# A change to a kernel

A Trainium2 kernel in raw Bass for eight cores. Each change is traced through the code before it is run; then its result is given, and at the end why.

## The inputs

From the reference program:

~~~python
D_MODEL = 2048
BATCH = 1
SEQ = 256
DEPTH = 1
GRID_W = 64
NA_HEADS = 16
NA_HEAD_DIM = 64
NA_WIDTH = NA_HEADS * NA_HEAD_DIM
NA_WIN_R = 8
NA_WIN_C = 16
GLA_HEADS = 4
GLA_DK = D_MODEL // (2 * GLA_HEADS)
GLA_DV = D_MODEL // GLA_HEADS
GLA_K = GLA_HEADS * GLA_DK
GLA_V = GLA_HEADS * GLA_DV
GLA_GATE_RANK = 16
GLA_TAU = 16.0
GLA_CHUNK = 64
PEER_HEADS = 8
PEER_NKEYS = 128
PEER_N = PEER_NKEYS * PEER_NKEYS
PEER_DKEY = 256
PEER_TOPK = 16
PEER_BLOCK = 128
PLE_DIM = 256
LN_EPS = 1e-5
DEEPNORM_ALPHA = (2.0 * DEPTH) ** 0.25
DEEPNORM_BETA = (8.0 * DEPTH) ** -0.25
IN_SPLITS = (NA_WIDTH, NA_WIDTH, NA_WIDTH, GLA_K, GLA_K, GLA_V, GLA_V, GLA_GATE_RANK, GLA_GATE_RANK, D_MODEL, D_MODEL)
IN_WIDTH = sum(IN_SPLITS)
IN_SPLIT_POINTS = tuple(int(c) for c in np.cumsum(IN_SPLITS)[:-1])
kernel_name = 'hybrid_natten_gla_peer_encoder'
_drawn_inputs = setup_inputs
def setup_inputs(seed: int = 0) -> dict:
    key = jax.random.key(seed)
    ks = jax.random.split(key, 25)
    def nrm(k, shape, scale):
        return jax.random.normal(k, shape, jnp.float32) * scale
    L, D = DEPTH, D_MODEL
    return {
        'x': nrm(ks[0], (BATCH, SEQ, D), 1.0),
        'p': nrm(ks[1], (L, BATCH, SEQ, PLE_DIM), 1.0),
        'ln_emb_g': 1.0 + nrm(ks[2], (D,), 0.02),
        'ln_emb_b': nrm(ks[3], (D,), 0.02),
        'w_in': nrm(ks[4], (L, D, IN_WIDTH), D ** -0.5),
        'b_in': nrm(ks[5], (L, IN_WIDTH), 0.01),
        'na_rpb': nrm(ks[6], (L, NA_HEADS, 2 * NA_WIN_R - 1, 2 * NA_WIN_C - 1), 0.1),
        'gla_gk_up_f': nrm(ks[7], (L, GLA_GATE_RANK, GLA_K), GLA_GATE_RANK ** -0.5),
        'gla_gk_bias_f': nrm(ks[8], (L, GLA_K), 0.01),
        'gla_gk_up_b': nrm(ks[9], (L, GLA_GATE_RANK, GLA_K), GLA_GATE_RANK ** -0.5),
        'gla_gk_bias_b': nrm(ks[10], (L, GLA_K), 0.01),
        'gla_norm_g': 1.0 + nrm(ks[11], (L, GLA_DV), 0.02),
        'w_proj_a': nrm(ks[12], (L, NA_WIDTH, D), NA_WIDTH ** -0.5),
        'w_proj_b': nrm(ks[13], (L, GLA_V, D), GLA_V ** -0.5),
        'w_out': nrm(ks[14], (L, D, D), DEEPNORM_BETA * D ** -0.5),
        'ln_a_g': 1.0 + nrm(ks[15], (L, D), 0.02),
        'ln_a_b': nrm(ks[16], (L, D), 0.02),
        'peer_wq': nrm(ks[17], (L, D, PEER_HEADS * PEER_DKEY), D ** -0.5),
        'peer_sub_keys': nrm(ks[18], (L, PEER_HEADS, 2, PEER_NKEYS, PEER_DKEY // 2), (PEER_DKEY // 2) ** -0.5),
        'peer_u': nrm(ks[19], (L, PEER_N, D), D ** -0.5),
        'peer_v': nrm(ks[20], (L, PEER_N, D), DEEPNORM_BETA),
        'w_ple': nrm(ks[21], (L, PLE_DIM, D), DEEPNORM_BETA * PLE_DIM ** -0.5),
        'w_ple_gate': nrm(ks[22], (L, D, D), D ** -0.5),
        'ln_b_g': 1.0 + nrm(ks[23], (L, D), 0.02),
        'ln_b_b': nrm(ks[24], (L, D), 0.02),
    }
def setup_inputs(seed=0):
    import zlib
    import numpy as np
    out = dict(_drawn_inputs(seed))
    spreads = {}
    factors = {'b_in': 2.969,
     'na_rpb': 2.956,
     'gla_gk_bias_f': 8.0,
     'gla_gk_bias_b': 8.0,
     'gla_norm_g': 3.68,
     'ln_b_g': 2.88,
     'ln_b_b': 2.837}
    for name, (base, spread) in spreads.items():
        noise = np.random.default_rng([zlib.crc32(name.encode()), seed]).standard_normal(out[name].shape)
        drawn = base * np.exp(spread * noise) if base else spread * noise
        out[name] = jnp.asarray(drawn.astype(out[name].dtype))
    for name, factor in factors.items():
        out[name] = (out[name] * factor).astype(out[name].dtype)
    return out
~~~

## The kernel

This version passes the check below. Parts that the changes do not touch are left out, as marked.

~~~python
from contextlib import ExitStack
import concourse.bass as bass
from concourse import mybir
CORES = 8
P = 128
D = 2048
T = 256
OWN = T // CORES
KC = D // P
FOLD = P // OWN
FW = D // FOLD
BLOCKS = T // P
NA_HEADS, NA_DIM, GRID_W, WIN_R, WIN_C = 16, 64, 64, 8, 16
NA_W = NA_HEADS * NA_DIM
GLA_HEADS, DK, DV, RANK, TAU = 4, 256, 512, 16, 16.0
GLA_K = GLA_HEADS * DK
KB = GLA_K // P
PEER_HEADS, NKEYS, TOPK = 8, 128, 16
HP = 2 * PEER_HEADS
SLOTS = PEER_HEADS * TOPK * OWN // P
# ... lines 21 to 25 left out
DECAY_W = T + OWN
# ... lines 27 to 33 left out
C_LR = C_GG + D
C_GA = C_LR + 2 * RANK
C_GB = C_GA + D
RING = 9
# ... lines 38 to 56 left out
    for at, tile in ((2, ("rank", 0)), (4, ("up", 0)), (8, ("up", 1))):
        order.insert(at, tile)
    return order
STREAM = _stream()
AT = {tile: n for n, tile in enumerate(STREAM)}
DONE = {m: AT[m, n - 1] + 1 for m, n in TILES_OF.items()}
GATHERS = len(STREAM)
ROWS_RING = 6
LIGHT = SPREAD + LATE + ("y",)
LIGHT_AT = {m: n for n, m in enumerate(LIGHT)}
LIGHT_BANK = {m: 4 + n % 2 for n, m in enumerate(LIGHT)}
SHORT = ([f"decay{n}" for n in range(2 * KB)] +
# ... lines 69 to 73 left out
SHORT_AT = {name: n for n, name in enumerate(SHORT)}
FOLDED = ["a_g", "a_b", "b_g", "b_b", "norm", "gg", "ga", "gb", "gv", "q"]
K_IDENT = 0
K_GROUP = K_IDENT + P
K_SAME = K_GROUP + P
# ... lines 79 to 85 stand in the diff
V_NK = V_GK + KB
V_NV = V_NK + KB
V_RANK = V_NV + KB
V_COLS = V_RANK + 1
class Line:
    def __init__(self, eng, sem, nop=False):
        self.eng, self.sem, self.n, self.nop = eng, sem, 0, nop
    def step(self, ins):
        self.n += 1
        ins.then_inc(self.sem, 1)
        self.eng.wait_ge(self.sem, self.n)
        if self.nop:
# ... lines 98 to 104 stand in the diff
            return ctx.enter_context(nc.sbuf_tensor(name, [P, cols], dt))
        def sem(name):
            return ctx.enter_context(nc.semaphore(name))
        ring = sb("weight_ring", RING * TILE)
        const = sb("constants", K_COLS)
        vec = sb("vector_table", V_COLS)
        fold = sb("folded_tables", 3 * FW)
        xn = sb("x_normed", BLOCKS * D)
        h_t = sb("h_features", KC * T)
        logs = sb("decay_logs", 2 * BLOCKS * GLA_K)
        decay = sb("decays", 2 * KB * DECAY_W)
        k_t = sb("keys_by_feature", KB * T)
# ... lines 117 to 127 left out
        h_own = sb("h_own", FW)
        silu = sb("gla_gate", FW)
        sig_a = sb("sig_a", FW)
        sig_b = sb("sig_b", FW)
        tmp = sb("folded_tmp", FW)
        cur = sb("folded_sum", FW)
        h2 = sb("h2_own", FW)
        rest = sb("residual2", FW)
        t_a = sb("transposed_a", FW)
        t_b = sb("transposed_b", FW)
        p_own = sb("p_t_own", PLE // P * OWN)
        ones = sb("ones", P)
        eps = sb("eps", 1)
        w_sel = sb("expert_weight_sel", SLOTS * OWN)
        ln_st = sb("norm_stats", BLOCKS * 4 * 6)
        ln_mv = sb("norm_mean_var", 2 * BLOCKS)
        ln_sd = sb("norm_std", 2 * BLOCKS)
        ln_shift = sb("norm_shift", 1)
        small = sb("small", 32)
# ... lines 147 to 152 stand in the diff
        logs_abs = decay[:, 0:2 * BLOCKS * GLA_K]
        att_h = decay[:, 0:KC * P]
        na_v = logs[:, 0:NA_W + FAR_V]
        na_s = logs[:, 2 * NA_W:2 * NA_W + 4 * NEAR]
        na_pt = logs[:, 3 * NA_W:3 * NA_W + 5 * P]
        key_t = xn[:, 0:HP * NKEYS]
        rows = xn[:, D:2 * D]
        scores = h_t[:, 0:4 * NKEYS]
        score_rest = h_t[:, 512:1024]
        pairs = h_t[:, 1024:1536]
        pair_rest = h_t[:, 1536:2048]
        match = h_t[:, 2048:2560]
        top_v = h_t[:, 2560:2624]
        top_f = h_t[:, 2624:2688]
        pair_v = h_t[:, 2688:2720]
# ... lines 168 to 173 stand in the diff
        ident = const[:, K_IDENT:K_IDENT + P]
        same = const[:, K_SAME:K_SAME + P]
# ... lines 176 to 181 stand in the diff
            return m.unsqueeze(2).to_broadcast([P, BLOCKS, GLA_HEADS, OWN])
        def decay_sums(tb, d):
            a = K_SUMS + (tb * 2 + d) * DECAY_W
            return const[:, a:a + DECAY_W]
        def folded_table(name, a=0, b=FW):
            n = FOLDED.index(name)
            return 32 * (n % 4), n // 4 * FW + a, n // 4 * FW + b
        def column(at):
            return vec[:, at:at + 1]
# ... lines 191 to 200 stand in the diff
        tile_used, hidden_done, rows_used = sem("tile_used"), sem("hidden_done"), sem("rows_used")
        consts_set = sem("consts_set")
        dve_line, act_line, top_line = sem("dve_line"), sem("act_line"), sem("top_line")
        emb_var, emb_std, emb_shift = sem("emb_var"), sem("emb_std"), sem("emb_shift")
        normed = [sem("normed_0"), sem("normed_1")]
        turned, feat_act, feat_dve = sem("x_turned"), sem("features_act"), sem("features_dve")
        rank_taken, z_min, z_abs = (sem(n) for n in ("rank_taken", "z_min", "z_abs"))
        log_done, logs_ready, decayed = sem("log_done"), sem("logs_ready"), sem("decayed")
        short_done = sem("short_done")
        short_taken = [sem("short_taken_6"), sem("short_taken_7")]
        light_taken = [sem("light_taken_4"), sem("light_taken_5")]
        heavy_act, heavy_dve = sem("all_tokens_taken_act"), sem("all_tokens_taken_dve")
        att_ready, sums_ready, shift_ready = sem("att_ready"), sem("row_sums_ready"), sem("att_shift_ready")
        gg_sig, a_sig, b_sig, rms_done = (sem(n) for n in ("gla_gate_sig", "sig_a_ready", "sig_b_ready", "rms_done"))
        na_max, na_exp, na_probs = sem("na_max"), sem("na_exp"), sem("na_probs")
        gains_done = sem("gains_done")
        merged, ln_square, h2_ready, out_ready = (sem(n) for n in (
            "merged", "ln_square", "h2_ready", "out_ready"))
# ... lines 219 to 224 stand in the diff
        def wait_short(eng, name):
            eng.wait_ge(short_done, SHORT_AT[name] + 1)
        def wait_short_taken(eng, name):
            n = SHORT_AT[name]
            eng.wait_ge(short_taken[n % 2], n // 2 + 1)
# ... lines 230 to 233 left out
        def short_free(pe, name):
            n = SHORT_AT[name]
            emitted.append(name)
# ... lines 237 to 241 left out
        def _(sp):
            def source(m, k):
                whole = {"pa": w_proj_a, "pb": w_proj_b, "wo": w_out, "wq": peer_wq, "pg": w_ple_gate, "ple": w_ple}
# ... lines 245 to 251 left out
            sp.dma_start(const[:, 0:K_SAME], consts[:, 0:K_SAME]).then_inc(ident_landed, 16)
            sp.dma_start(vec[:], vectors).then_inc(ident_landed, 16)
            for tt in range(BLOCKS):
                for half in range(2):
                    a = tt * D + half * (D // 2)
                    sp.dma_start(xn[:, a:a + D // 2],
                                 x_in[2 * tt + half]).then_inc(x_landed[2 * tt + half], 16)
            for r in range(4):
                sp.dma_start(fold[32 * r:32 * r + FOLD, :], folded[r]).then_inc(fold_landed, 16)
            for pos, (m, k) in enumerate(STREAM):
                if (m, k) == ("up", 0):
                    sp.dma_start(const[:, K_SAME:K_COLS], consts[:, K_SAME:K_COLS]).then_inc(tables_landed, 16)
                if pos >= RING:
                    sp.wait_ge(tile_used, pos - RING + 1)
                dst, src = source(m, k)
                sp.dma_start(dst, src).then_inc(landed[pos % RING], 16)
# ... lines 268 to 271 left out
        def _(pool):
            pool.wait_ge(tile_used, AT["gk", 0])
            pool.dma_start(bias[:], na_bias).then_inc(own_landed, 16)
            pool.dma_start(p_own[:], p_t).then_inc(own_landed, 16)
            wait_short(pool, f"att_h{KC // 4 - 1}")
# ... lines 277 to 293 stand in the diff
                return pe.matmul(dst, lhs, rhs, start=start, stop=stop, skip_group_check=True)
            def spread(dst, name, a=0, b=FW, stop=True):
                p, a, b = folded_table(name, a, b)
                return mm(dst, group[p:p + FOLD, :], fold[p:p + FOLD, a:b], True, stop)
            def arrive(pos):
                pe.wait_ge(landed[pos % RING], 16 * (pos // RING + 1))
            pe.wait_ge(ident_landed, 32)
            for tt in range(BLOCKS):
                pe.wait_ge(normed[tt], 1)
                for c in range(KC):
                    a = tt * D + c * P
                    ins = pe.transpose(bank(c // 2, c % 2 * T + tt * P, c % 2 * T + (tt + 1) * P), xn[:, a:a + P], ident)
# ... lines 306 to 311 left out
            def low_rank():
# ... lines 313 to 316 left out
                ins.then_inc(tile_used, 1)
            def expand(d):
# ... lines 319 to 328 left out
                ins.then_inc(tile_used, 1)
# ... lines 330 to 333 left out
            def light(m, k, lhs, table):
# ... lines 335 to 353 left out
                ins.then_inc(tile_used, 1)
            def heavy(m, k):
# ... lines 356 to 379 left out
                ins.then_inc(tile_used, 1)
# ... lines 381 to 439 left out
            def short_table(job, name):
                short_free(pe, job)
                spread(bank(short_bank(job)), name).then_inc(short_done, 1)
# ... lines 443 to 470 left out
            def na_values():
# ... lines 472 to 479 left out
                for g in range(4):
                    for c in range(FOLD):
                        h, p = 4 * c + g, (g % 2 * 2 + g // 2) * P + c * OWN
                        mm(head(g, c), na_pt[:, p:p + OWN], na_v[:, h * NA_DIM:(h + 1) * NA_DIM], g == 0, False)
                for g in range(4):
                    for c in range(FOLD):
                        r, f = slice(FAR * c, FAR * (c + 1)), 4 * P + (g % 2 * 2 + g // 2) * OWN
                        v = NA_W + g * NA_DIM
                        ins = mm(head(g, c), na_pt[r, f:f + OWN], na_v[r, v:v + NA_DIM], False, True)
                ins.then_inc(short_done, 1)
            def na_out_turned():
# ... lines 491 to 499 stand in the diff
            def norm_sums(x, m, n):
                wait_light_taken(pe, m)
                add_groups(f"{x}_sum", 0)
                pe.wait_ge(ln_square, n)
                add_groups(f"{x}_var", 2)
            def repeat_rows(c):
                name = f"rows{c}"
                short_free(pe, name)
                r = slice(OWN * c, OWN * (c + 1))
                mm(bank(short_bank(name)), same[r, :], h2[r, :], True, True).then_inc(short_done, 1)
            def key_scores():
# ... lines 511 to 514 left out
                for q in range(4):
                    for c in range(FOLD):
                        ins = mm(bank(n, q * NKEYS, (q + 1) * NKEYS, OWN * c, OWN * (c + 1)),
# ... lines 518 to 532 left out
            after = {n: [] for n in range(len(STREAM))}
# ... lines 534 to 536 left out
            after[first + 2 * KB].append(gq_turned)
            after[first + 2 * KB + 1].append(nq_turned)
            first = AT["gk", 7] + 8
            after[first].append(gla_att)
            after[first + 1].append(att_turned)
            after[first + 2].append(own_rows)
            after[first + 5].append(att_row_sums)
            for n in range(KC // 4):
                after[first + 6 + n].append(lambda n=n: att_of_h(n))
            after[first + 10].append(lambda: short_table("norm", "norm"))
            first = AT["nk", 7] + 3
            for n in range(2):
                after[first + n].append(lambda n=n: na_scores(n))
                after[first + 6 + n].append(lambda n=n: na_turn(n))
            first = AT["nv", 7] + 2
            after[first + 2].append(na_values)
            after[first + 3].append(na_out_turned)
            after[first + 4].append(final_gains)
            for c in range(FOLD):
# ... lines 556 to 561 stand in the diff
                         "pa": (lambda c: lambda k: y_t[:, k * OWN:(k + 1) * OWN], None),
                         "pb": (blocks_of(t_a), None), "wo": (blocks_of(t_b), None),
                         "wq": (blocks_of(t_a), None), "pg": (blocks_of(t_a), None),
                         "ple": (lambda c: lambda k: p_own[:, k * OWN:(k + 1) * OWN], None)}
            for pos, (m, k) in enumerate(STREAM):
                if k == 0 and m not in HEAVY:
# ... lines 568 to 575 left out
                    if m == "ple":
# ... lines 577 to 588 left out
                elif m == "up":
                    expand(k)
                elif m in HEAVY:
                    heavy(m, k)
                else:
                    lhs, table = weight_of[m]
                    light(m, k, lhs, table)
# ... lines 596 to 606 stand in the diff
                ins.then_inc(rows_used, 1)
            norm_sums("b", "y", 2)
        @block.scalar
        def _(act):
            line = Line(act, act_line)
            def taken(name, ins):
                ins.then_inc(short_taken[SHORT_AT[name] % 2], 1)
            def copy_short(name, dst, a=0, b=FW):
                wait_short(act, name)
                taken(name, act.activation(dst, bank(short_bank(name), a, b), ACT.Copy))
            act.wait_ge(consts_set, 1)
            for tt in range(BLOCKS):
# ... lines 619 to 621 left out
                if tt == 0:
                    act.wait_ge(emb_shift, 1)
                    act.activation(xn[:, 0:D], xn[:, 0:D], ACT.Identity, scale=ln_sd[:, 1:2],
# ... lines 625 to 632 left out
            act.wait_ge(tile_used, AT["rank", 0] + 1)
            act.activation(rank_t[0:64, :], bank(0, 0, T, 0, 64), ACT.Identity,
                           bias=vec[0:64, V_RANK:V_RANK + 1]).then_inc(rank_taken, 1)
            half = BLOCKS * GLA_K
            for d in range(2):
                act.wait_ge(z_min, d + 1)
                act.activation(logs_abs[:, d * half:(d + 1) * half], ps[:, 0:half], ACT.Abs).then_inc(z_abs, 1)
# ... lines 640 to 647 left out
            def take_light(m, dst, func, scale=1.0, width=FW):
                act.wait_ge(tile_used, DONE[m])
# ... lines 650 to 662 left out
            def take_heavy(m, at, dst, step, tokens):
                act.wait_ge(tile_used, DONE[m])
# ... lines 665 to 687 left out
            act.wait_ge(tile_used, DONE["gv"])
            line.step(act.activation(tmp[:], bank(LIGHT_BANK["gv"]), ACT.Square, accum_out=small[:, 4:5]))
            act.activation(small[:, 5:6], small[:, 4:5], ACT.Sqrt, bias=eps[:], scale=1.0 / DV).then_inc(rms_done, 1)
            copy_short("o_t", t_a[:])
            act.wait_ge(tile_used, DONE["nv"])
            act.activation(na_v[:, 0:FW], bank(0), ACT.Copy).then_inc(heavy_act, 1)
            copy_short("m_t", t_b[:])
            def norm_spread(x):
                name = f"{x}_var"
                wait_short_taken(act, f"{x}_sum")
                act.activation(tmp[:], cur[:], ACT.Square, bias=small[:, 1:2], accum_out=small[:, 2:3]).then_inc(ln_square, 1)
                wait_short(act, name)
                ins = act.activation(small[:, 3:4], bank(short_bank(name), 0, 1), ACT.Sqrt, bias=eps[:], scale=1.0 / D)
# ... lines 701 to 703 left out
            for c in range(FOLD):
                copy_short(f"rows{c}", rows[:, c * FW:(c + 1) * FW])
            act.wait_ge(h2_ready, 1)
            light_out("wq", take_light("wq", tmp[:], ACT.Copy))
            copy_short("pq_t", t_b[:])
# ... lines 709 to 719 stand in the diff
        def _(dve):
            line = Line(dve, dve_line)
            def taken(name, ins):
                ins.then_inc(short_taken[SHORT_AT[name] % 2], 1)
            dve.memset(ones[:], 1.0)
            dve.memset(eps[:], EPS).then_inc(consts_set, 1)
            for tt in range(BLOCKS):
                for q in range(4):
                    if q % 2 == 0:
                        dve.wait_ge(x_landed[2 * tt + q // 2], 16)
                    ins = dve.bn_stats(ln_st[:, (tt * 4 + q) * 6:(tt * 4 + q + 1) * 6],
                                       xn[:, tt * D + q * FW:tt * D + (q + 1) * FW])
                line.step(ins)
                dve.bn_aggr(ln_mv[:, 2 * tt:2 * tt + 2], ln_st[:, tt * 24:(tt + 1) * 24]).then_inc(emb_var, 1)
                dve.wait_ge(emb_std, tt + 1)
                line.step(dve.reciprocal(ln_sd[:, 2 * tt + 1:2 * tt + 2], ln_sd[:, 2 * tt:2 * tt + 1]))
                if tt == 0:
                    dve.wait_ge(emb_var, 1)
                    dve.scalar_tensor_tensor(out=ln_shift[:], in0=ln_mv[:, 0:1], scalar=-1.0, in1=ln_sd[:, 1:2],
                                             op0=ALU.mult, op1=ALU.mult).then_inc(emb_shift, 1)
                else:
                    dve.wait_ge(emb_var, 2)
                    v = xn[:, tt * D:(tt + 1) * D]
                    dve.tensor_scalar(v, v, ln_mv[:, 2 * tt:2 * tt + 1], ln_sd[:, 2 * tt + 1:2 * tt + 2],
                                      ALU.subtract, ALU.mult).then_inc(normed[1], 1)
# ... lines 745 to 751 left out
            half = BLOCKS * GLA_K
            for d in range(2):
                dve.wait_ge(tile_used, AT["up", d] + 1)
                dve.tensor_scalar(logs[:, d * half:(d + 1) * half], ps[:, 0:half], 0.0, None, ALU.min).then_inc(z_min, 1)
            dve.wait_ge(z_min, 2)
            for d in range(2):
                dve.wait_ge(log_done, d + 1)
                v = logs[:, d * half:(d + 1) * half]
                dve.tensor_tensor(v, v, logs_abs[:, d * half:(d + 1) * half], ALU.subtract).then_inc(logs_ready, 1)
# ... lines 761 to 764 left out
            wait_short_taken(dve, f"decay{2 * KB - 2}")
            wait_short_taken(dve, f"decay{2 * KB - 1}")
            def light_out(m, ins):
                ins.then_inc(light_taken[LIGHT_AT[m] % 2], 1)
            def take_heavy(m, at, dst, step, tokens):
                dve.wait_ge(tile_used, DONE[m])
# ... lines 771 to 803 left out
            dve.tensor_tensor(att[:], att[:], att_b[:], ALU.add).then_inc(att_ready, 1)
# ... lines 805 to 811 left out
            dve.tensor_tensor(group_sums[g, :], row_sums[g, :], group[g, :], ALU.mult).then_inc(sums_ready, 1)
# ... lines 813 to 836 left out
            dve.tensor_scalar(small[:, 8:12], small[:, 16:20], -1.0, None, ALU.mult).then_inc(na_max, 1)
            dve.wait_ge(na_exp, 1)
            line.step(dve.reciprocal(small[:, 20:24], small[:, 12:16]))
            dve.tensor_tensor(by_head, by_head, small[:, 20:24].unsqueeze(2).to_broadcast([P, 4, NEAR]),
                              ALU.mult).then_inc(na_probs, 1)
# ... lines 842 to 849 left out
            dve.wait_ge(tile_used, DONE["nv"])
            dve.tensor_copy(na_v[:, FW:NA_W + FAR_V], ps[:, FW:NA_W + FAR_V]).then_inc(heavy_dve, 1)
# ... lines 852 to 854 left out
            shift = vec[:, V_NV:V_NV + KB].rearrange("p (c b) -> p b c", b=2).unsqueeze(3).to_broadcast([P, 2, FOLD, OWN])
            taken("na_out_t", dve.tensor_tensor(y_t[:].rearrange("p (c b t) -> p b c t", b=2, t=OWN),
                                                bank(short_bank("na_out_t"), 0, 256).rearrange("p (b c t) -> p b c t", b=2, t=OWN),
                                                shift, ALU.add))
            wait_light_taken(dve, "gb")
            dve.wait_ge(tile_used, DONE["pb"])
            light_out("pb", dve.tensor_tensor(cur[:], sig_b[:], bank(LIGHT_BANK["pb"]), ALU.mult))
            wait_light_taken(dve, "ga")
            dve.wait_ge(tile_used, DONE["pa"])
            light_out("pa", dve.tensor_tensor(sig_a[:], sig_a[:], bank(LIGHT_BANK["pa"]), ALU.mult))
            wait_light_taken(dve, "pb")
            wait_light_taken(dve, "pa")
            dve.tensor_tensor(cur[:], cur[:], sig_a[:], ALU.add).then_inc(merged, 1)
            def layer_norm(x, n, gain, shift, dst, done):
                wait_short(dve, f"{x}_sum")
                ins = dve.tensor_scalar(small[:, 1:2], bank(short_bank(f"{x}_sum"), 0, 1), -1.0 / D, None, ALU.mult)
# ... lines 871 to 877 stand in the diff
                line.step(dve.reciprocal(small[:, 7:8], small[:, 3:4]))
                dve.scalar_tensor_tensor(out=dst[:], in0=cur[:], scalar=small[:, 7:8], in1=bank(shift),
                                         op0=ALU.mult, op1=ALU.add).then_inc(done, 1)
            dve.wait_ge(tile_used, DONE["wo"])
            wait_short_taken(dve, "h_own")
            ins = dve.scalar_tensor_tensor(out=cur[:], in0=h_own[:], scalar=ALPHA, in1=bank(LIGHT_BANK["wo"]),
                                           op0=ALU.mult, op1=ALU.add, accum_out=small[:, 0:1])
# ... lines 885 to 887 left out
            def best16(x, left, values, index):
                top.step(dve.max(values[:, 0:8], x))
                top.step(dve.max_index(index[:, 0:8], values[:, 0:8], x))
                top.step(dve.match_replace(left, values[:, 0:8], x, LOWEST))
                top.step(dve.max(values[:, 8:16], left))
                top.step(dve.max_index(index[:, 8:16], values[:, 8:16], left))
# ... lines 894 to 909 left out
            for hh in range(2):
                k = slice(hh * TOPK, (hh + 1) * TOPK)
                ins = dve.tensor_scalar(gate[:, k], pair_v[:, k], pair_v[:, hh * TOPK:hh * TOPK + 1], None, ALU.subtract)
            ins.then_inc(gates_shifted, 1)
            dve.tensor_scalar(ranks[:, 0:2 * TOPK], pair_p[:], 4, None, ALU.logical_shift_right)
            top.step(dve.tensor_scalar(ranks[:, 2 * TOPK:4 * TOPK], pair_p[:], 15, None, ALU.bitwise_and))
            top.step(dve.tensor_copy(ranks_f, ranks[:]))
            matched = match.rearrange("p (a b) -> p a b", b=TOPK)
            for ab in range(2):
                r = ranks_f[:, ab * 2 * TOPK:(ab + 1) * 2 * TOPK].unsqueeze(2).to_broadcast([P, 2 * TOPK, TOPK])
                top.step(dve.tensor_tensor(matched, r, iota.unsqueeze(1).to_broadcast([P, 2 * TOPK, TOPK]), ALU.is_equal))
                for hh in range(2):
                    at = (2 * hh + ab) * TOPK
                    v = matched[:, hh * TOPK:(hh + 1) * TOPK]
                    ins = dve.tensor_tensor(v, v, top_f[:, at:at + TOPK].unsqueeze(1).to_broadcast([P, TOPK, TOPK]), ALU.mult)
                top.step(ins)
                top.step(dve.tensor_reduce(row_col[:, ab * 2 * TOPK:(ab + 1) * 2 * TOPK], matched, AX.X, ALU.add))
            dve.scalar_tensor_tensor(out=experts[:], in0=row_col[:, 0:2 * TOPK], scalar=float(NKEYS),
                                     in1=row_col[:, 2 * TOPK:4 * TOPK], op0=ALU.mult, op1=ALU.add).then_inc(experts_ready, 1)
            dve.wait_ge(gates_exp, 1)
            by_head16 = gate[:].rearrange("p (h k) -> p h k", h=2)
# ... lines 931 to 936 stand in the diff
                wait_light_taken(dve, "pg")
                dve.wait_ge(tile_used, DONE["ple"])
# ... lines 939 to 961 stand in the diff
            light_out("y", ins)
            layer_norm("b", 2, 2, 3, tmp, out_ready)
def _own_tokens(core):
    import numpy as np
    own = np.arange(core * OWN, (core + 1) * OWN)
    start = np.clip(own % GRID_W - WIN_C // 2, 0, GRID_W - WIN_C)
    col = np.arange(T) % GRID_W
# ... lines 969 to 972 left out
    return own, np.concatenate([own, np.flatnonzero(near), np.flatnonzero(far)])
def _constants(core):
    import numpy as np
    own, order = _own_tokens(core)
    first, last = own[0], own[-1]
    c = np.zeros((P, K_COLS), np.float32)
    p, q = np.arange(P)[:, None], np.arange(P)[None]
    c[:, K_IDENT:K_IDENT + P] = p == q
# ... lines 981 to 987 stand in the diff
    t, j = order[:, None], order[None]
    sums = np.zeros((2, T, DECAY_W), np.float32)
    sums[0, :, :T] = ((j < t) & (t < first)).astype(np.float32) - ((first <= t) & (t <= j) & (j <= last))
    sums[1, :, :T] = ((last < t) & (t < j)).astype(np.float32) - ((j <= t) & (t <= last) & (j >= first))
# ... lines 992 to 994 left out
    c[:, K_SUMS:] = sums.reshape(2, BLOCKS, P, DECAY_W).transpose(2, 1, 0, 3).reshape(P, -1)
    return c
def _shared(a):
    import numpy as np
    w, b = a["w_in"][0], a["b_in"][0]
    w_rank = np.zeros((D, 64), w.dtype)
    up = np.zeros((2, 32, GLA_K), w.dtype)
    vectors = np.zeros((P, V_COLS), b.dtype)
    for d, x in enumerate(("f", "b")):
        at = C_LR + d * RANK
        w_rank[:, 32 * d:32 * d + RANK] = w[:, at:at + RANK]
        vectors[32 * d:32 * d + RANK, V_RANK] = b[at:at + RANK]
# ... lines 1007 to 1015 left out
    tables = {"a_g": a["ln_a_g"], "a_b": a["ln_a_b"],
              "b_g": a["ln_b_g"], "b_b": a["ln_b_b"], "norm": np.tile(a["gla_norm_g"].reshape(-1), FOLD),
# ... lines 1018 to 1021 left out
    tiles = []
    for m, at in IN_COLS.items():
# ... lines 1024 to 1064 left out
~~~

## The check

Each version is built for the chip and then run in the instruction-level simulator with its race detector on. The run must end, and the outputs must be finite and agree with the reference within bounds. A version can fail by a data race, a semaphore race, a deadlock, NaN or inf, wrong values, a read of memory that it has not written, or a refusal by the build. The simulator fills memory that was never written with NaN and refuses most reads of bytes that still belong to an earlier tile.

## Change 1, to the kernel above

~~~diff
--- before.py
+++ after.py
@@ -79,7 +79,9 @@
 K_TOKEN = K_SAME + P
 K_MASK = K_TOKEN + OWN
 K_IOTA = K_MASK + 2 * BLOCKS * OWN
-K_SUMS = K_IOTA + TOPK
+K_PLACE = K_IOTA + P
+K_PART = K_PLACE + P
+K_SUMS = K_PART + 1
 K_COLS = K_SUMS + BLOCKS * 2 * DECAY_W
 V_GAIN, V_SHIFT = 0, KC
 V_GK = 2 * KC
@@ -98,7 +100,7 @@
             self.eng.nop(nofuse=True)
 def encoder_layer(nc, x_in, consts, vectors, folded, na_bias, w_in, w_rank, decay_up,
                   w_proj_a, w_proj_b, w_out, p_t, w_ple, peer_wq, keys, w_ple_gate, peer_u, peer_v, out):
-    F32, U32 = mybir.dt.float32, mybir.dt.uint32
+    F32, U32, BF16 = mybir.dt.float32, mybir.dt.uint32, mybir.dt.bfloat16
     ALU, ACT, AX = mybir.AluOpType, mybir.ActivationFunctionType, mybir.AxisListType
     with ExitStack() as ctx:
         def sb(name, cols, dt=F32):
@@ -147,6 +149,11 @@
         hidden = sb("hidden", 3 * SLOTS)
         gate = sb("expert_gate", SLOTS)
         experts = sb("expert_index", SLOTS, U32)
+        experts_v = sb("expert_index_once", SLOTS, U32)
+        pick = sb("picks_by_token", 8 * OWN)
+        pick_u = sb("pick_ranks", 3 * OWN, U32)
+        rank_u = sb("expert_ranks", 3 * P, U32)
+        small_b = sb("rank_tables", 7 * P, BF16)
         top_i = sb("top_index", 4 * TOPK, U32)
         pair_p = sb("pair_pos", 2 * TOPK, U32)
         ranks = sb("pair_ranks", 4 * TOPK, U32)
@@ -168,6 +175,15 @@
         ranks_f = h_t[:, 2720:2784]
         row_col = h_t[:, 2784:2848]
         gate_sum = h_t[:, 2848:2852]
+        row_of = decay[:, 0:D].bitcast(BF16)
+        col_of = logs[:, 0:D].bitcast(BF16)
+        row_t = k_t[:, 0:D].bitcast(BF16)
+        place_of = decay[:, 0:OWN * P]
+        tile_of = logs[:, D:2 * D]
+        tile_w = logs[:, 0:OWN * SLOTS]
+        looked = h_t[:, 0:OWN // 2 * P]
+        held, held_t, total, above, ident_b, rank_hi, rank_lo = (small_b[:, n * P:(n + 1) * P] for n in range(7))
+        row_p, col_p, id_p, rank_p, tile_p, line_p, w_p, spare_p = (pick[:, n * OWN:(n + 1) * OWN] for n in range(8))
         ps = ctx.enter_context(nc.psum_tensor("psum", [P, 8 * FW], F32))
         def bank(n, a=0, b=FW, p0=0, p1=P):
             return ps[p0:p1, n * FW + a:n * FW + b]
@@ -176,6 +192,9 @@
         group = const[:, K_GROUP:K_GROUP + P]
         token = const[:, K_TOKEN:K_TOKEN + OWN]
         iota = const[:, K_IOTA:K_IOTA + TOPK]
+        iota_all = const[:, K_IOTA:K_IOTA + P]
+        iota_tile = const[:, K_IOTA:K_IOTA + SLOTS]
+        place = const[:, K_PLACE:K_PLACE + P]
         def mask(d):
             a = K_MASK + d * BLOCKS * OWN
             m = const[:, a:a + BLOCKS * OWN].rearrange("p (j i) -> p j i", j=BLOCKS)
@@ -191,10 +210,17 @@
         def slot(pos, a=0, b=TILE, p0=0, p1=P):
             s = pos % RING * TILE
             return ring[p0:p1, s + a:s + b]
+        def rows_place(n):
+            if n < SLOTS:
+                return n % ROWS_RING
+            i = (n - SLOTS) % RING
+            return ROWS_RING + i if i < RING - ROWS_RING else (SLOTS + i - (RING - ROWS_RING)) % ROWS_RING
         def rows_slot(n, a=0, b=TILE):
-            return slot(GATHERS + n % ROWS_RING, a, b)
+            return slot(GATHERS + rows_place(n), a, b)
+        def rows_count(n):
+            return sum(rows_place(i) == rows_place(n) for i in range(n + 1))
         landed = [sem(f"tile_landed_{n}") for n in range(RING)]
-        gathered = [sem(f"rows_gathered_{n}") for n in range(ROWS_RING)]
+        gathered = [sem(f"rows_gathered_{n}") for n in range(RING)]
         x_landed = [sem(f"x_landed_{n}") for n in range(2 * BLOCKS)]
         ident_landed, fold_landed, tables_landed, own_landed, keys_landed = (sem(n) for n in (
             "ident_landed", "folded_landed", "tables_landed", "own_landed", "keys_landed"))
@@ -219,6 +245,14 @@
         ple_sig, rest_ready, gates_shifted, gates_exp = (sem(n) for n in (
             "ple_sig", "residual2_ready", "gates_shifted", "gates_exp"))
         experts_ready, gelu_done, weights_ready = sem("experts_ready"), sem("gelu_done"), sem("expert_weights_ready")
+        picks_coded, counted, held_ready, held_turned = (sem(n) for n in (
+            "picks_coded", "experts_counted", "experts_held", "held_turned"))
+        held_taken, picks_turned, picks_taken, ranked = (sem(n) for n in (
+            "held_taken", "picks_turned", "picks_taken", "experts_ranked"))
+        ranks_split, looked_up, lookup_taken, placed = (sem(n) for n in (
+            "ranks_split", "ranks_looked_up", "lookup_taken", "picks_placed"))
+        listed, once_ready, weights_placed, weights_moved = (sem(n) for n in (
+            "experts_listed", "experts_once_ready", "weights_placed", "weights_moved"))
         out_stored = sem("out_stored")
         def short_bank(name):
             return 6 + SHORT_AT[name] % 2
@@ -277,17 +311,30 @@
             pool.dma_start(key_t, keys).then_inc(keys_landed, 16)
             pool.wait_ge(experts_ready, 1)
             for n in range(2 * SLOTS):
-                if n < ROWS_RING:
-                    pool.wait_ge(tile_used, GATHERS + n - RING + 1)
-                elif n < SLOTS + ROWS_RING:
-                    pool.wait_ge(hidden_done, n - ROWS_RING + 1)
+                g = n % SLOTS
+                if n < SLOTS:
+                    if n < ROWS_RING:
+                        pool.wait_ge(tile_used, GATHERS + n - RING + 1)
+                    else:
+                        pool.wait_ge(hidden_done, n - ROWS_RING + 1)
+                    pool.indirect_dma_start(
+                        out=rows_slot(n), out_offset=None, in_=peer_u,
+                        in_offset=bass.IndirectOffsetOnAxis(ap=experts[:, g:g + 1], axis=0),
+                    ).then_inc(gathered[rows_place(n)], 16)
+                    continue
+                if g == 0:
+                    pool.wait_ge(once_ready, 1)
+                if g < RING - ROWS_RING:
+                    pool.wait_ge(tile_used, GATHERS + ROWS_RING + g - RING + 1)
+                elif g < RING:
+                    pool.wait_ge(hidden_done, SLOTS - ROWS_RING + g - (RING - ROWS_RING) + 1)
                 else:
-                    pool.wait_ge(rows_used, n - SLOTS - ROWS_RING + 1)
-                g = n % SLOTS
+                    pool.wait_ge(rows_used, g - RING + 1)
                 pool.indirect_dma_start(
-                    out=rows_slot(n), out_offset=None, in_=peer_u if n < SLOTS else peer_v,
-                    in_offset=bass.IndirectOffsetOnAxis(ap=experts[:, g:g + 1], axis=0),
-                ).then_inc(gathered[n % ROWS_RING], 16)
+                    out=rows_slot(n), out_offset=None, in_=peer_v,
+                    in_offset=bass.IndirectOffsetOnAxis(ap=experts_v[:, g:g + 1], axis=0),
+                    bounds_check=NKEYS * NKEYS - 1, oob_is_err=False,
+                ).then_inc(gathered[rows_place(n)], 16)
         @block.tensor
         def _(pe):
             def mm(dst, lhs, rhs, start, stop):
@@ -491,9 +538,56 @@
                 wait_short_taken(pe, "na_out")
                 turn("na_out_t", nq, 2)
             def final_gains():
-                for n, name in enumerate(("a_g", "a_b", "b_g", "b_b")):
-                    ins = spread(bank(n), name)
-                ins.then_inc(gains_done, 1)
+                spread(bank(0), "a_g")
+                spread(bank(1), "a_b").then_inc(gains_done, 1)
+            def last_gains():
+                pe.wait_ge(lookup_taken, OWN // 4)
+                spread(bank(2), "b_g")
+                spread(bank(3), "b_b").then_inc(gains_done, 1)
+            def by_token(t, n, a=0):
+                return t[:, a + n * P:a + (n + 1) * P]
+            def count_experts():
+                pe.wait_ge(picks_coded, 1)
+                for t in range(OWN):
+                    ins = mm(bank(0, 0, P), by_token(row_of, t), by_token(col_of, t), t == 0, t == OWN - 1)
+                ins.then_inc(counted, 1)
+            def turn_picks():
+                for n in range(OWN // 4):
+                    if n >= 3:
+                        pe.wait_ge(picks_taken, n - 2)
+                    for t in range(4):
+                        ins = mm(bank(1 + n % 3, t * P, (t + 1) * P), by_token(row_of, 4 * n + t), ident_b, True, True)
+                    ins.then_inc(picks_turned, 1)
+            def rank_experts():
+                pe.wait_ge(held_ready, 1)
+                mm(bank(0, P, 2 * P), held, ident_b, True, True).then_inc(held_turned, 1)
+                pe.wait_ge(held_taken, 1)
+                mm(bank(0, 2 * P, 3 * P), held_t, above, True, False)
+                mm(bank(0, 2 * P, 3 * P), above, total, False, True).then_inc(ranked, 1)
+            def look_up():
+                pe.wait_ge(ranks_split, 1)
+                pe.wait_ge(picks_taken, OWN // 4)
+                for n in range(OWN // 4):
+                    if n >= 3:
+                        pe.wait_ge(lookup_taken, n - 2)
+                    for t in range(4):
+                        dst = bank(1 + n % 3, t * P, (t + 1) * P)
+                        mm(dst, by_token(row_t, 4 * n + t), rank_hi, True, False)
+                        ins = mm(dst, by_token(row_t, 4 * n + t), rank_lo, False, True)
+                    ins.then_inc(looked_up, 1)
+            def list_experts():
+                pe.wait_ge(placed, 1)
+                for t in range(OWN):
+                    ins = mm(bank(0, 3 * P, 3 * P + 2 * SLOTS), by_token(place_of, t),
+                             tile_of[:, t * 2 * SLOTS:(t + 1) * 2 * SLOTS], t == 0, t == OWN - 1)
+                ins.then_inc(listed, 1)
+            def place_weights():
+                pe.wait_ge(weights_placed, 1)
+                for t in range(OWN):
+                    ins = mm(bank(0, t * SLOTS, (t + 1) * SLOTS), by_token(place_of, t),
+                             tile_w[:, t * SLOTS:(t + 1) * SLOTS], True, True)
+                    if t % 16 == 15:
+                        ins.then_inc(weights_moved, 1)
             def add_groups(name, col):
                 short_free(pe, name)
                 mm(bank(short_bank(name), 0, 1), same, small[:, col:col + 1], True, True).then_inc(short_done, 1)
@@ -556,6 +650,11 @@
                 after[AT["wq", 2 + 2 * c]].append(lambda c=c: repeat_rows(c))
             after[AT["pg", 0]].append(pq_turned)
             after[AT["pg", 1]].append(key_scores)
+            after[AT["pg", 12]].append(count_experts)
+            after[AT["pg", 13]].append(turn_picks)
+            after[AT["pg", 14]].append(rank_experts)
+            after[AT["pg", 15]].append(look_up)
+            after[AT["ple", 1]] += [last_gains, list_experts]
             weight_of = {"gq": (own_columns, ("q", 0, 256)), "nq": (own_columns, ("q", 256, 512)),
                          "gg": (own_columns, ("gg",)), "ga": (own_columns, ("ga",)), "gb": (own_columns, ("gb",)),
                          "gv": (lambda c: lambda k: att_h[:, k * P + c * OWN:k * P + (c + 1) * OWN], ("gv",)),
@@ -596,11 +695,11 @@
                 for short in after[pos]:
                     short()
             wait_light_taken(pe, LIGHT[LIGHT_AT["y"] - 2])
+            place_weights()
+            pe.wait_ge(weights_ready, 2)
             for g in range(SLOTS):
-                if g % (SLOTS // 2) == 0:
-                    pe.wait_ge(weights_ready, g // (SLOTS // 2) + 1)
                 n = SLOTS + g
-                pe.wait_ge(gathered[n % ROWS_RING], 16 * (n // ROWS_RING + 1))
+                pe.wait_ge(gathered[rows_place(n)], 16 * rows_count(n))
                 for c in range(FOLD):
                     ins = mm(bank(LIGHT_BANK["y"], 0, FW, OWN * c, OWN * (c + 1)), w_sel[:, g * OWN:(g + 1) * OWN],
                              rows_slot(n, c * FW, (c + 1) * FW), g == 0, g == SLOTS - 1)
@@ -709,11 +808,19 @@
             copy_short("key_scores", scores)
             act.wait_ge(gates_shifted, 1)
             act.activation(gate[:], gate[:], ACT.Exp).then_inc(gates_exp, 1)
+            for n in range(OWN // 4):
+                act.wait_ge(picks_turned, n + 1)
+                act.activation(row_t[:, n * FW:(n + 1) * FW], bank(1 + n % 3), ACT.Copy).then_inc(picks_taken, 1)
+            act.wait_ge(held_turned, 1)
+            act.activation(held_t, bank(0, P, 2 * P), ACT.Copy).then_inc(held_taken, 1)
             light_out("pg", take_light("pg", sig_a[:], ACT.Sigmoid))
             for half in range(2):
                 a, b = half * SLOTS // 2, (half + 1) * SLOTS // 2
                 act.wait_ge(hidden_done, b)
                 act.activation(hidden[:, SLOTS + a:SLOTS + b], hidden[:, a:b], ACT.Gelu).then_inc(gelu_done, 1)
+            by_tile = w_sel[:].rearrange("p (g t) -> p t g", t=OWN)
+            act.wait_ge(weights_moved, 1)
+            act.activation(by_tile[:, 0:16], bank(0).rearrange("p (t g) -> p t g", g=SLOTS), ACT.Copy).then_inc(weights_ready, 1)
             act.activation(small[:, 24:25], eps[:], ACT.Sqrt)
             norm_spread("b")
         @block.vector
@@ -871,7 +978,7 @@
                 taken(f"{x}_sum", ins)
                 wait_short_taken(dve, f"{x}_sum")
                 dve.wait_ge(ln_square, n)
-                dve.wait_ge(gains_done, 1)
+                dve.wait_ge(gains_done, n)
                 line.step(dve.scalar_tensor_tensor(out=cur[:], in0=cur[:], scalar=small[:, 1:2], in1=bank(gain),
                                                    op0=ALU.add, op1=ALU.mult))
                 wait_short_taken(dve, f"{x}_var")
@@ -931,6 +1038,71 @@
             line.step(dve.tensor_reduce(gate_sum[:, 0:2], by_head16, AX.X, ALU.add))
             line.step(dve.reciprocal(gate_sum[:, 2:4], gate_sum[:, 0:2]))
             line.step(dve.tensor_tensor(by_head16, by_head16, gate_sum[:, 2:4].unsqueeze(2).to_broadcast([P, 2, TOPK]), ALU.mult))
+            def spread_by(x, n):
+                return x.unsqueeze(2).to_broadcast([P, OWN, n])
+            def along(x, n):
+                return x.unsqueeze(1).to_broadcast([P, OWN, n])
+            def by_token(t, n):
+                return t.rearrange("p (t n) -> p t n", n=n)
+            def code_picks():
+                dve.tensor_copy(ident_b, ident)
+                dve.tensor_scalar(above, iota_all, const[:, K_PART:K_PART + 1], None, ALU.is_gt)
+                dve.transpose(row_p, row_col[:, 0:2 * TOPK])
+                line.step(dve.transpose(col_p, row_col[:, 2 * TOPK:4 * TOPK]))
+                dve.scalar_tensor_tensor(out=id_p, in0=row_p, scalar=float(NKEYS), in1=col_p, op0=ALU.mult, op1=ALU.add)
+                dve.tensor_tensor(by_token(row_of, P), along(iota_all, P), spread_by(row_p, P), ALU.is_equal)
+                dve.tensor_tensor(by_token(col_of, P), along(iota_all, P), spread_by(col_p, P),
+                                  ALU.is_equal).then_inc(picks_coded, 1)
+            def hold_experts():
+                dve.wait_ge(counted, 1)
+                line.step(dve.tensor_scalar(held, bank(0, 0, P), 1.0, None, ALU.min))
+                line.step(dve.tensor_reduce(small[:, 26:27], held, AX.X, ALU.add))
+                dve.tensor_scalar(total, ones[:], small[:, 26:27], None, ALU.mult).then_inc(held_ready, 1)
+            def split_ranks():
+                dve.wait_ge(ranked, 1)
+                line.step(dve.tensor_copy(rank_u[:, 0:P], bank(0, 2 * P, 3 * P)))
+                dve.tensor_scalar(rank_u[:, P:2 * P], rank_u[:, 0:P], SLOTS - 1, None, ALU.bitwise_and)
+                line.step(dve.tensor_scalar(rank_u[:, 2 * P:3 * P], rank_u[:, 0:P], (P - 1) * SLOTS, None, ALU.bitwise_and))
+                dve.tensor_copy(rank_lo, rank_u[:, P:2 * P])
+                dve.tensor_copy(rank_hi, rank_u[:, 2 * P:3 * P]).then_inc(ranks_split, 1)
+            def take_ranks(n):
+                dve.wait_ge(looked_up, n + 1)
+                if n >= 4:
+                    dve.wait_ge(lookup_taken, n - 3)
+                for t in range(4):
+                    at = 4 * n + t
+                    ins = dve.scalar_tensor_tensor(out=looked[:, at % 16 * P:(at % 16 + 1) * P], in0=bank(1 + n % 3, t * P, (t + 1) * P), scalar=1.0,
+                                                   in1=col_of[:, at * P:(at + 1) * P], op0=ALU.mult, op1=ALU.mult,
+                                                   accum_out=rank_p[:, at:at + 1])
+                ins.then_inc(lookup_taken, 1)
+            def split_places():
+                dve.wait_ge(lookup_taken, OWN // 4)
+                line.step(dve.tensor_copy(pick_u[:, 0:OWN], rank_p))
+                dve.tensor_scalar(pick_u[:, OWN:2 * OWN], pick_u[:, 0:OWN], SLOTS - 1, None, ALU.bitwise_and)
+                line.step(dve.tensor_scalar(pick_u[:, 2 * OWN:3 * OWN], pick_u[:, 0:OWN], 5, None, ALU.logical_shift_right))
+                dve.tensor_copy(tile_p, pick_u[:, OWN:2 * OWN])
+                line.step(dve.tensor_copy(line_p, pick_u[:, 2 * OWN:3 * OWN]))
+            tiles = by_token(tile_of, 2 * SLOTS)
+            def code_tiles():
+                line.step(dve.tensor_tensor(tiles[:, :, SLOTS:2 * SLOTS], along(iota_tile, SLOTS), spread_by(tile_p, SLOTS),
+                                            ALU.is_equal))
+                dve.tensor_tensor(tiles[:, :, 0:SLOTS], tiles[:, :, SLOTS:2 * SLOTS], spread_by(id_p, SLOTS), ALU.mult)
+            def code_places(n):
+                t = slice(n * OWN // 2, (n + 1) * OWN // 2)
+                ins = dve.tensor_tensor(by_token(place_of, P)[:, t], along(place, P)[:, t], spread_by(line_p, P)[:, t],
+                                        ALU.is_equal)
+                if n == 1:
+                    ins.then_inc(placed, 1)
+            def take_list():
+                dve.wait_ge(listed, 1)
+                ids, times = bank(0, 3 * P, 3 * P + SLOTS), bank(0, 3 * P + SLOTS, 3 * P + 2 * SLOTS)
+                line.step(dve.tensor_scalar(spare_p, times, 1.0, None, ALU.max))
+                line.step(dve.reciprocal(spare_p, spare_p))
+                line.step(dve.tensor_tensor(spare_p, spare_p, ids, ALU.mult))
+                line.step(dve.tensor_scalar(rank_p, times, 0.5, 4.0 * NKEYS * NKEYS, ALU.is_lt, ALU.mult))
+                dve.scalar_tensor_tensor(out=experts_v[:], in0=spare_p, scalar=0.25, in1=rank_p, op0=ALU.add,
+                                         op1=ALU.add).then_inc(once_ready, 1)
+            code_picks()
             wait_short_taken(dve, f"rows{FOLD - 2}")
             wait_short_taken(dve, f"rows{FOLD - 1}")
             def residual():
@@ -939,23 +1111,30 @@
                 line.step(dve.tensor_tensor(rest[:], sig_a[:], bank(LIGHT_BANK["ple"]), ALU.mult))
                 line.step(dve.scalar_tensor_tensor(out=rest[:], in0=h2[:], scalar=ALPHA, in1=rest[:], op0=ALU.mult,
                                                    op1=ALU.add))
-            def expert_weights(half):
-                n = SLOTS // 2
-                a, b = half * n, (half + 1) * n
-                dve.wait_ge(gelu_done, half + 1)
-                w = hidden[:, 2 * SLOTS + a:2 * SLOTS + b]
-                line.step(dve.tensor_tensor(w, hidden[:, SLOTS + a:SLOTS + b], gate[:, a:b], ALU.mult))
-                dve.tensor_tensor(w_sel[:, a * OWN:b * OWN].rearrange("p (g t) -> p g t", t=OWN),
-                                  token.unsqueeze(1).to_broadcast([P, n, OWN]),
-                                  w.unsqueeze(2).to_broadcast([P, n, OWN]), ALU.mult).then_inc(weights_ready, 1)
-            for g in range(SLOTS):
-                dve.wait_ge(gathered[g % ROWS_RING], 16 * (g // ROWS_RING + 1))
+            def expert_weights():
+                dve.wait_ge(gelu_done, 2)
+                w = hidden[:, 2 * SLOTS:3 * SLOTS]
+                line.step(dve.tensor_tensor(w, hidden[:, SLOTS:2 * SLOTS], gate[:], ALU.mult))
+                line.step(dve.transpose(w_p, w))
+                dve.tensor_tensor(by_token(tile_w, SLOTS), tiles[:, :, SLOTS:2 * SLOTS], spread_by(w_p, SLOTS),
+                                  ALU.mult).then_inc(weights_placed, 1)
+                dve.wait_ge(weights_moved, 2)
+                dve.tensor_copy(w_sel[:].rearrange("p (g t) -> p t g", t=OWN)[:, 16:32],
+                                bank(1).rearrange("p (t g) -> p t g", g=SLOTS)).then_inc(weights_ready, 1)
+            def hidden_of(g):
+                dve.wait_ge(gathered[rows_place(g)], 16 * rows_count(g))
                 dve.scalar_tensor_tensor(out=rows_slot(g), in0=rows_slot(g), scalar=1.0, in1=rows, op0=ALU.mult, op1=ALU.mult,
                                          accum_out=hidden[:, g:g + 1]).then_inc(hidden_done, 1)
-                if g == SLOTS // 2:
-                    residual()
-                    expert_weights(0)
-            expert_weights(1)
+            beside = {0: [hold_experts], 1: [split_ranks], 2: [lambda: take_ranks(0), lambda: take_ranks(1)],
+                      3: [lambda: take_ranks(2), lambda: take_ranks(3), lambda: take_ranks(4)],
+                      4: [lambda: take_ranks(5), lambda: take_ranks(6)], 5: [lambda: take_ranks(7), split_places],
+                      6: [code_tiles], 8: [lambda: code_places(0)], 10: [lambda: code_places(1)],
+                      16: [take_list], 18: [residual]}
+            for g in range(SLOTS):
+                hidden_of(g)
+                for work in beside.get(g, []):
+                    work()
+            expert_weights()
             dve.wait_ge(rows_used, SLOTS)
             ins = dve.scalar_tensor_tensor(out=cur[:], in0=rest[:], scalar=1.0, in1=bank(LIGHT_BANK["y"]),
                                            op0=ALU.mult, op1=ALU.add, accum_out=small[:, 0:1])
@@ -981,7 +1160,10 @@
     c[:, K_SAME:K_SAME + P] = p % OWN == q % OWN
     c[:, K_GROUP:K_GROUP + P] = p % 32 == q // OWN
     c[:, K_TOKEN:K_TOKEN + OWN] = p % OWN == np.arange(OWN)[None]
-    c[:, K_IOTA:K_IOTA + TOPK] = np.arange(TOPK)
+    c[:, K_IOTA:K_IOTA + P] = q
+    k = np.arange(P)
+    c[:, K_PLACE + 8 * (k % 16) + (k // 16 + k % 16 // 2) % 8] = k
+    c[:, K_PART] = k
     seen = np.stack([order[:, None] <= own[None], order[:, None] > own[None]])
     c[:, K_MASK:K_MASK + 2 * BLOCKS * OWN] = (
         seen.reshape(2, BLOCKS, P, OWN).transpose(2, 0, 1, 3).reshape(P, -1))
~~~

### Trace

1. Hunks in order.
- Constants: iota widened to 128 columns, `K_PLACE` and `K_PART` added, `K_SUMS` moved.
- Buffers: `experts_v`, `pick`, `pick_u`, `rank_u`, `small_b`; views over `decay`, `logs`, `k_t`, `h_t`.
- Ring: `rows_place`, `rows_count`, nine `gathered` semaphores.
- Sixteen new semaphores.
- Pool: U rows by `experts`, V rows by `experts_v` with a bounds check.
- PE: `final_gains` split; seven new jobs on banks 0 to 3; schedule at pg 12 to 15 and ple 1; tail waits.
- ACT: takes transposed picks, `held_t` and half of `w_sel`.
- DVE: gains wait is `n`; ranking code runs beside the 32 hidden sums.
- `_constants`: fills the new columns.

2. Sizes. SLOTS = 8·16·32/128 = 32, OWN = 32. `row_of`: 2048 fp32 columns = 4096 bf16 = 32·128. `place_of` takes 4096 of the 4608 in `decay`. `tile_of` takes 32·64 = 2048 (`logs` 2048:4096), and `tile_w` 1024. `row_t` fills the 2048 of `k_t`. `looked` is `h_t` 0:2048, clear of `row_col` at 2784. `pick` splits into 8 and `small_b` into 7, as named. Growth is 964+128+1024+384+1536+1792 = 5828 bytes per partition. Some allocations are in lines left out, so the total cannot be formed.

3. Are the picks laid out correctly? `dve.transpose(row_p, row_col[:, 0:2 * TOPK])` transposes 32×32 blocks: partition 32c+t, slot k becomes partition 32c+k, column t. Each column then holds one token's 128 picks. `w_p` is made from `w` the same way, so weights and picks match. `id_p` follows a `line.step` on the second transpose; `row_p` came earlier on the FIFO engine and completed before it.

4. Ranking. `counted`: bank 0, columns 0:128, holds [row, col] counts; both operands are bf16 and the output fp32. `held` = min(count,1). `held_t` as lhsT times `above` gives held columns before c; `above` as lhsT times `total` gives full rows before r. Counts up to 128 are exact in bf16. The rank splits into bits 0:5 and a multiple of 32 up to 4064, both exact in bf16. A rank of 4096 can occur only after every held expert, at an entry nobody picks. `rank_lo` and `rank_hi` read `rank_u` after `line.step`.

5. Does `start=True` in bank 0 hurt an open group? The transposed `held` is a finished group before `mm(bank(0, 2 * P, 3 * P), held_t, above, True, False)`. The flag clears bits, not data, and the next matmul adds where bits are set. The Trainium skill's PSUM page gives this rule. In `look_up` each hi/lo pair closes before the next start. No partial sum is lost.

6. Banks 1 to 3, trip by trip. `turn_picks` n = 0,1,2 use banks 1,2,3; n = 3 reuses bank 1 after `picks_taken` 1; n = 7 uses bank 2 after 5. `look_up` starts after `picks_taken` 8; n = 3 waits for `lookup_taken` 1. `take_ranks(4)` reuses `looked` columns 0:512 after `lookup_taken` 1; `take_ranks(7)` after 4. No bank has two engines at once.

7. Bank 0 sharing. DVE reads counts, then `held_ready` lets PE write; ACT reads columns 128:256 while PE waits on `held_taken`; DVE reads 256:384 after `ranked`. PE returns to bank 0 only after `placed`, then after `weights_placed`, both following the DVE reads. `place_weights` puts t 0..15 in bank 0 and 16..31 in bank 1. ACT reads bank 0 after `weights_moved` 1, DVE bank 1 after 2. PE has left bank 0 by then.

8. Gains. Banks 0 and 1 hold layer norm a's tables; DVE reads them before it signals `picks_coded`. Banks 2 and 3 are written after `lookup_taken` 8, with the second `gains_done`; `dve.wait_ge(gains_done, n)` asks 2 for "b". Both increments come from PE in order.

9. Could the new PE waits starve the gathers? Gathers 0 to 3 need pg 9 to 12 used. `light` increments `tile_used` before the job list runs, so `count_experts` at pg 12 does not block gather 3. This takes pg and then two ple tiles at the stream's end; `_stream` is left out. Gathers 4 and 5 need pg 13 and 14. DVE at g = 0 waits for `counted`. At g = 1 it waits for `ranked`, which needs `turn_picks` (ACT, already past `gates_exp`), `held_ready` from g = 0, and `held_taken`. At g = 2 it waits for `looked_up` 2, written at pg 15 with no DVE wait for n < 3. At g = 3, `looked_up` 5 needs `lookup_taken` 2, and takes are interleaved one by one. At g = 5, take 7 needs `lookup_taken` 5, met at g = 3. PE at ple 1 then needs `placed` from g = 10; hidden sums to 10 need gathers 6..10, which need only `hidden_done`. DVE at g = 16 needs `listed`. No cycle. ACT's `pg` take precedes its GELU, and `residual` at 18 needs it; PE finished pg 15 before then.

10. V ring. g = 0,1,2 use ring places 6,7,8, last used by pg 15, ple 0 and ple 1; for g = 0 the wait is GATHERS−2, which covers pg 15. g = 3: place (32)%6 = 2, last used by n = 26, wait `hidden_done` 27. g = 8: place 37%6 = 1, last n = 31, wait 32. g = 9: place 6, wait `rows_used` 1. g = 31: i = 4, place 33%6 = 3, previous user g = 22, wait 23. `rows_count` counts both phases, so each threshold matches, and no semaphore has two transfers in flight.

11. Empty lines. `times` = 0 gives 65536, over the bound 16383, so the row is skipped and stale bytes stay. These are finite U products, older V rows or weight tiles, all full slots ordered before the V gather. The matching `w_sel` entries are exactly 0, so the product is 0, provided bytes were written. Places 0..5 were filled by the U gathers, 6..8 by the last tiles. `spare_p` guards the division with max(times,1).

12. List values. `ids`/`times` gives the id within rounding, +0.25 makes truncation and rounding agree. `place` is a permutation: for fixed k%16 the eight k//16 fall on eight columns. The same `place_of` serves listing and weighting, so lines agree. Distinct experts ≤ 4096 = 128·32, so rank>>5 ≤ 127.

13. Overlays. `row_of` is dead once `looked_up` 8 is seen, before `code_places(0)` at g = 8. `col_of` is dead before `tile_w`: PE by `counted`, DVE by `lookup_taken` 8. `w_sel` is written by ACT and DVE in disjoint token columns; PE waits `weights_ready` 2. `row_t` overlays keys that PE used earlier in its own order. `small[:, 26:27]` shows no other user in the printed lines.

14. Operand legality. No DVE instruction takes two PSUM tensors; `take_ranks` has PSUM in0 and SBUF in1. All DVE operands start at partition 0. Bitwise ops stay u32. Matmul pairs are bf16/bf16 or fp32/fp32.

15. Forecast: every suspicion closed. The riskiest new access is PE's read of skipped V lines, closed by the filled slots and the zero weights. What remains is unseen space use and the bounds-check form. A pass is expected.

Verdict before the run: it passes the check (chance of passing: 79 in 100).

### Result

The version passed the check. It also gave the right result on a Trainium2 chip.

## Why change 1 passed

A near version failed with a data race:

~~~text
RaceCondition: Single-core race (core 0)
WRITE(h_features) without proper synchronization with prior op WRITE(h_features) which is DVE instruction #163, but this WRITE is only synchronized with DVE instructions through #161.
[cut]
~~~

From that version to this one:

~~~diff
--- before.py
+++ after.py
@@ -182,5 +182,5 @@
         tile_of = logs[:, D:2 * D]
         tile_w = logs[:, 0:OWN * SLOTS]
-        looked = h_t[:, 0:P]
+        looked = h_t[:, 0:OWN // 2 * P]
         held, held_t, total, above, ident_b, rank_hi, rank_lo = (small_b[:, n * P:(n + 1) * P] for n in range(7))
         row_p, col_p, id_p, rank_p, tile_p, line_p, w_p, spare_p = (pick[:, n * OWN:(n + 1) * OWN] for n in range(8))
@@ -1068,7 +1068,9 @@
             def take_ranks(n):
                 dve.wait_ge(looked_up, n + 1)
+                if n >= 4:
+                    dve.wait_ge(lookup_taken, n - 3)
                 for t in range(4):
                     at = 4 * n + t
-                    ins = dve.scalar_tensor_tensor(out=looked, in0=bank(1 + n % 3, t * P, (t + 1) * P), scalar=1.0,
+                    ins = dve.scalar_tensor_tensor(out=looked[:, at % 16 * P:(at % 16 + 1) * P], in0=bank(1 + n % 3, t * P, (t + 1) * P), scalar=1.0,
                                                    in1=col_of[:, at * P:(at + 1) * P], op0=ALU.mult, op1=ALU.mult,
                                                    accum_out=rank_p[:, at:at + 1])
~~~

The easiest place to break is `looked`, the scratch output of `take_ranks`. No printed line reads it back; only `accum_out` is wanted. Every call still writes it, and the eight calls make 32 writes.

This version gives `looked` 16 slots of 128 columns, chosen by `at % 16`. Calls 0 to 3 fill slots 0 to 15. Call 4 returns to slots 0 to 3 after `dve.wait_ge(lookup_taken, n - 3)` has asked for 1, the increment on the last write of call 0. Call 7 returns to slots 12 to 15 after count 4, given by call 3. The increment sits on the last of four writes on a FIFO engine, so it covers all four.

The near version had `looked = h_t[:, 0:P]` with `out=looked`, so all 32 writes shared 128 columns and no wait stood between the four writes of one call. Its message names a WRITE of `h_features` against DVE instruction #163, with the later write synchronized only through #161. The message does not name the lines, but the two versions differ only in where `looked` is written and in the wait before it, and the repair passed, so the pair is two writes of `looked` in `take_ranks`.

The deciding rule comes from the message: queue order on DVE does not order two writes of the same bytes; a wait or an explicit drain must cover the earlier one. Whether the near version would go wrong on a chip is not run.

The trace in hindsight. The forecast was right. Step 6 decided it: "`take_ranks(4)` reuses `looked` columns 0:512 after `lookup_taken` 1; `take_ranks(7)` after 4", which recounts correctly.

Step 9 is false in "with no DVE wait for n < 3": `look_up` opens with `pe.wait_ge(ranks_split, 1)`, a wait on DVE, met at g = 1. The finding of no cycle stands.

Step 2 checked `looked` against `row_col` only, not against earlier writes of `scores` and `pairs` in the same columns; some of those lines are left out. Step 9's tile numbers rest on the left-out `_stream`, and step 13's `row_t` on left-out uses of the keys. The pass settles the open doubts on space and on the bounds-check form.

To carry over. When an instruction is added only for its accumulator output, check its throwaway output too: each reuse of those bytes needs a wait or an explicit drain that covers the earlier write, even on the same engine.
